# A change to a kernel

A Trainium2 kernel in raw Bass. Each change is traced through the code before it is run; then its result is given, and at the end why.

## The inputs

From the reference program:

~~~python
D_MODEL = 2048
BATCH = 1
SEQ = 256
DEPTH = 2
CHUNK = 64
N_MIXERS = 2
Q_BLOCK = 128
MLA_HEADS = 16
QK_NOPE = 128
QK_ROPE = 64
V_HEAD = 128
Q_LORA = 512
KV_LORA = 512
ROPE_THETA = 10000.0
MLA_QK = QK_NOPE + QK_ROPE
MLA_WIDTH = MLA_HEADS * V_HEAD
MLA_IN = Q_LORA + KV_LORA + QK_ROPE + MLA_WIDTH
ML_HEADS = 8
ML_QK = 128
ML_V = 256
ML_QK_WIDTH = ML_HEADS * ML_QK
ML_WIDTH = ML_HEADS * ML_V
CONV_W = 4
ML_IN = 2 * ML_QK_WIDTH + 2 * ML_WIDTH + 2 * ML_HEADS + ML_WIDTH
ALPHA = (2 * DEPTH) ** 0.25
BETA = (8 * DEPTH) ** -0.25
EPS = 1e-6
DEPTH_2 = 1
HEAD_DIM = 128
N_HEADS_A = D_MODEL // 256
N_KV_A = max(1, N_HEADS_A // 4)
N_HEADS_B = D_MODEL // 256
GRID_W = 64
NA_ROWS = 8
NA_COLS = 16
ROPE_AXIS_DIM = HEAD_DIM // 2
D_FF = -(-(8 * D_MODEL) // (3 * 256)) * 256
NORM_EPS = 1e-6
D_IN = sum(IN_SPLITS)
_drawn_inputs = setup_inputs
def setup_inputs(seed=0):
    out = dict(first_inputs(seed))
    for name, value in second_inputs(seed + 1).items():
        if name != "x":
            out[name + "_2"] = value
    return out
def setup_inputs(seed=0):
    import zlib
    import numpy as np
    out = dict(_drawn_inputs(seed))
    spreads = {}
    factors = {'mla_q_norm': 8.0,
     'mla_kv_norm': 8.0,
     'ml_conv_b': 8.0,
     'ml_head_norm': 8.0,
     'b_ada_2': 3.21,
     'norm1_w_2': 8.0,
     'q_norm_w_2': 8.0,
     'k_norm_w_2': 8.0,
     'nat_rpb_2': 8.0,
     'norm2_w_2': 3.644}
    for name, (base, spread) in spreads.items():
        noise = np.random.default_rng([zlib.crc32(name.encode()), seed]).standard_normal(out[name].shape)
        drawn = base * np.exp(spread * noise) if base else spread * noise
        out[name] = __import__('jax').numpy.asarray(drawn.astype(out[name].dtype))
    for name, factor in factors.items():
        out[name] = (out[name] * factor).astype(out[name].dtype)
    return out
~~~

## The kernel

This version passes the check below. Parts that the changes do not touch are left out, as marked.

~~~python
from contextlib import ExitStack
import concourse.bass as bass
from concourse import mybir
import numpy as np
ALU = mybir.AluOpType
ACT = mybir.ActivationFunctionType
AX_X = mybir.AxisListType.X
F32 = mybir.dt.float32
F32R = mybir.dt.float32r
I32 = mybir.dt.int32
P = 128
SEQ = 256
TOK = SEQ // P
D = 2048
KD = D // P
COLS = 1024
HALF = 512
RING = 4
# ... lines 19 to 26 left out
N_A, N_KV, HD = 8, 2, 128
GRID_W, NA_COLS, REL_R, REL_C = 64, 16, 6, 31
HD_SCALE = float(HD) ** -0.5
D_FF = 5632
KF = D_FF // P
FFN_PASSES = D_FF // HALF
# ... lines 33 to 43 left out
B_Z = B_C + 16
B_QN = B_Z + 32
B_QR = B_QN + 8
B_KN = B_QR + 4
B_V = B_KN + 8
B_MO = B_V + 8
B_CONV = B_MO + 32
B_VOZ = B_CONV + 32
B_LO = B_VOZ + 96
B_QA = B_LO + 32
# ... lines 54 to 58 left out
B_WO = B_MERGE + 96
B_FFN = B_WO + 32
B_DOWN = B_FFN + 16 * FFN_PASSES
# ... lines 62 to 73 stand in the diff
SPLIT_BASE = {}
_total = {"act": 0, "dve": 0, "split": 0, "taps": 0, "product": 0}
# ... lines 76 to 83 left out
    SPLIT_BASE[_name] = _total[_kind]
# ... lines 85 to 95 left out
for _p in range(FFN_PASSES):
    LAST_BLOCK[f"ffn{_p}"] = B_FFN + 16 * (_p + 1)
BANKS_BEFORE = {_name: 4 * _n for _n, _name in enumerate(
    ("cT", "x1Ta", "x1Tb", "yTa", "yTb", "hTa", "hTb", "mTa", "mTb", "h2Ta", "h2Tb"))}
TURN_COUNT = {}
# ... lines 101 to 110 stand in the diff
N_UNITS = sum(ADA_BESIDE.values()) // KD
def two_block_kernel(nc, positions, x, xT, pack, const, gate_b, qk_norm, rpbT, mla_w_in, mla_w_qb, mla_w_kvb,
# ... lines 113 to 116 left out
    with ExitStack() as ctx:
        def at(name, kb, shape, dt=F32):
            return nc.alloc_sbuf_tensor_at(name, shape, dt, offset=BASE + int(kb * K))
# ... lines 120 to 124 left out
        XH = at("XH", 48, [P, KD, SEQ], F32R)
        XL = at("XL", 64, [P, KD, SEQ], F32R)
        X = at("X", 80, [P, TOK, D])
# ... lines 128 to 141 left out
        CH = at("CH", 184, [P, 8, SEQ], F32R)
        CL = at("CL", 192, [P, 8, SEQ], F32R)
# ... lines 144 to 161 left out
        h_norm = at("h_norm", 160, [P, TOK, D])
# ... lines 163 to 165 left out
        qaT = at("qaT", 144, [P, N_A, SEQ])
# ... lines 167 to 175 left out
        kaT = at("kaT", 180, [P, N_KV, SEQ])
# ... lines 177 to 181 left out
        FH = at("FH", 112, [P, KF, SEQ], F32R)
        FL = at("FL", 156, [P, KF, SEQ], F32R)
        xsq = at("xsq", 64, [P, 2 * TOK, COLS])
        g2_row = at("g2_row", 96, [P, D])
        final_row = at("final_row", 56, [P, D])
        tmp = at("tmp", 200, [P, COLS])
        ident = at("ident", 204, [P, P])
# ... lines 189 to 211 left out
        sin_t = at("sin_t", 108.5, [P, TOK, 32])
        pos_i = at("pos_i", 108.75, [P, TOK], I32)
        pos_f = at("pos_f", 108.78125, [P, TOK])
        inv_freq = at("inv_freq", 108.8125, [P, 32])
        gate_bias = at("gate_bias", 128.25, [64, 1])
        gi = at("gi", 129, [8, SEQ])
        gf = at("gf", 130, [8, SEQ])
        ge = at("ge", 131, [8, SEQ])
        gF = at("gF", 132, [8, SEQ])
        gM = at("gM", 133, [8, SEQ])
# ... lines 222 to 235 left out
        ps = ctx.enter_context(nc.psum_tensor("ps", [P, 8 * HALF], F32))
# ... lines 237 to 239 left out
        tiles_turned = sem("tiles_turned")
        turn_done = sem("turn_done")
        tile_split = sem("tile_split")
        taps_done = sem("taps_done")
        product_done = sem("product_done")
        freed_sem = {"act": sem("act_freed"), "dve": sem("dve_freed"), "split": tile_split, "taps": taps_done,
# ... lines 246 to 252 left out
        def ev(name):
            if name not in events:
                events[name] = sem("e_" + name)
            return events[name]
# ... lines 257 to 271 left out
        def grp(name):
            return GROUP[name] * 4 * HALF
        def T(name, tok, w=COLS):
# ... lines 275 to 280 left out
        def acc_part(u):
            vec, part = u // 4, (u % 4) * HALF
# ... lines 283 to 285 left out
        flat = "p a b -> p (a b)"
# ... lines 287 to 290 left out
        def _(sp):
            def rows(w, k):
                return w[bass.ds(k * P, P), :] if not isinstance(k, int) else w[k * P:(k + 1) * P, :]
            def stream(n0, nb, source):
                first = 0
                if n0 == 0:
                    for j in range(RING):
                        dst, src = source(j, j)
# ... lines 299 to 301 left out
                    first = 1
                with sp.Fori(first, nb // RING) as g:
                    for j in range(RING):
                        dst, src = source(RING * g + j, j)
# ... lines 306 to 309 left out
            def head_cols(w, per, h0, nh, off, width):
                def source(k, j):
                    src = rows(w, k).rearrange("p (h e) -> p h e", e=per)[:, h0:h0 + nh, off:off + width]
# ... lines 313 to 340 left out
            def two_rows(k, j):
                src = pairs[k] if isinstance(k, int) \
# ... lines 343 to 354 left out
            with sp.Fori(0, FFN_PASSES) as q:
                with sp.Fori(0, KD // RING) as g:
                    for j in range(RING):
                        for part, mat in enumerate((w_gate[0], w_up[0])):
                            sp.wait_ge(lo_ready, 16 * q + (RING * g + (B_FFN + j - RING + 1)))
# ... lines 360 to 364 left out
            for tok in range(TOK):
                for q in range(2):
                    sp.wait_ge(ev(f"result{q}"), tok + 1)
                    sp.dma_start(out[0, tok * P:(tok + 1) * P, q * COLS:(q + 1) * COLS],
                                 X[:, tok, q * COLS:(q + 1) * COLS]).then_inc(ev("stored"), 16)
            sp.wait_ge(ev("stored"), 64)
        @block.gpsimd
        def _(pool):
            def load(name, dst, src):
                pool.dma_start(dst, src).then_inc(ev(name), 16)
# ... lines 375 to 379 left out
            def ada_units(u0, u1):
                def four(u, g, wait):
                    for j in range(RING):
                        if wait:
                            pool.wait_ge(ada_used, 16 * u + (RING * g + (j - RING + 1)))
                        pool.dma_start(ada_raw[:, j, :],
                                       w_ada[0][bass.ds((RING * g + j) * P, P), bass.ds(u * HALF, HALF)]) \
                            .then_inc(ada_landed[j], 16)
                if u0 == 0:
                    four(0, 0, False)
                    with pool.Fori(1, KD // RING) as g:
                        four(0, g, True)
                    u0 = 1
                with pool.Fori(u0, u1) as u:
                    with pool.Fori(0, KD // RING) as g:
                        four(u, g, True)
# ... lines 396 to 399 left out
            load("pack", pk[:, :], pack)
            load("ident", ident[:, :], cst("ident"))
            load("pos", pos_i[:, :], positions)
            load("inv_freq", inv_freq[:, :], cst("inv_freq"))
            init_acc(0, acc_s[:, :, :].rearrange(flat), 0, 2 * D, 1)
            pool.wait_ge(block_done, 8)
            load("small1", small_raw[:, :, :],
                 mla_w_in[0][:, 2 * LORA:2 * LORA + ROPE].rearrange("(k p) n -> p k n", p=P))
            load("x", X[:, :, :], x[0].rearrange("(a p) n -> p a n", p=P))
            ada_units(0, 4)
# ... lines 410 to 417 left out
            for half in range(2):
                load("small2", small_raw[:, :, 32 * half:32 * half + 8],
                     ml_w_in[0][:, 6144 + 8 * half:6152 + 8 * half].rearrange("(k p) n -> p k n", p=P))
            init_acc(1, acc_g[:, :], 2 * D, D, 2)
            ada_units(5, 7)
            pool.wait_ge(*complete("gates"))
            for half in range(2):
# ... lines 425 to 431 stand in the diff
            load("tables2", cos2[:, :, :].rearrange(flat), cst("cos"))
            load("tables2", sin2[:, :, :].rearrange(flat), cst("sin"))
# ... lines 434 to 438 left out
            pool.wait_ge(ev("rel_zero"), 1)
# ... lines 440 to 445 stand in the diff
            pool.wait_ge(*complete("g1"))
# ... lines 447 to 451 left out
        def _(act):
# ... lines 453 to 462 left out
            def first4(n0):
                for j in range(RING):
                    hi_block(n0 + j, j, landed(n0 + j, j))
# ... lines 466 to 470 left out
            def rest(n0, nb, g0=1):
                c0 = landed(n0, 0)
                with act.Fori(g0, nb // RING) as g:
                    for j in range(RING):
                        hi_block(RING * g + (n0 + j), j, 16 * g + c0)
            def rest_blocks(n0, b0, b1, before=lambda b: None):
                for b in range(b0, b1):
                    before(b)
                    hi_block(n0 + b, b % RING, landed(n0 + b, b % RING))
# ... lines 480 to 482 left out
            def bank_turned(name, n):
                act.wait_ge(tiles_turned, BANKS_BEFORE[name] + n + 1)
# ... lines 485 to 494 left out
            def whole(name, dst, scale=1.0, width=4 * HALF):
                g = turn(name)
                src = ps[:, g:g + width]
                (nc.scalar.mul(dst, src, scale) if scale != 1.0 else nc.scalar.copy(dst, src)) \
                    .then_inc(freed_sem["act"], 1)
            def operand_part(names, part, event, gain, shift):
                name = names[part]
                g = grp(name)
                for k in range(8):
                    kk = 8 * part + k
# ... lines 505 to 515 stand in the diff
                    act.wait_ge(ev(event), 2 * q + tok + 1)
                    nc.scalar.activation(scratch(tok, q), X[:, tok, q * COLS:(q + 1) * COLS], ACT.Square,
                                         accum_out=ss[:, 2 * q + tok:2 * q + tok + 1]).then_inc(ev("x_squares"), 1)
            def rms_tile(n, squares):
                act.wait_ge(ev("x_squares"), squares)
                act.wait_ge(ev("rms"), n)
                nc.scalar.mul(h_norm[:, 0, :], X[:, 0, :], ry[:, 0:1]).then_inc(ev("h_normed"), 1)
            def attention(S, units, pr, prT, nm, rs, keys, H):
                for i in range(units + 6):
# ... lines 525 to 540 left out
                    if i >= 6 and i % 2 == 0:
                        h = (i - 6) // 2
                        act.wait_ge(S["backed"], h + 1)
                        nc.scalar.copy(H(h), ps[:, bank(S, 7):bank(S, 7) + SEQ]).then_inc(S["hi"], 1)
            for q in range(4):
                act.wait_ge(ev(f"xT{q}"), 16)
                nc.scalar.copy(XH[:, 4 * q:4 * q + 4, :], xT_raw[:, 4 * q:4 * q + 4, :]).then_inc(ev("x_hi"), 1)
# ... lines 548 to 600 left out
            def norm_first(half):
                xs = X[:, 0, half * COLS:(half + 1) * COLS]
                nc.scalar.activation(xs, xs, ACT.Identity, scale=ry[:, 0:1], bias=shift_col[:, 0:1]) \
                  .then_inc(ev("normed0"), 1)
# ... lines 605 to 630 left out
            turn("mlk")
            rest_blocks(B_VOZ, 4, 16, conv_before(1))
# ... lines 633 to 642 stand in the diff
            nc.scalar.activation(gF[:, :], gF[:, :], ACT.Exp, scale=-1.0).then_inc(ev("exp_m"), 1)
            first4(B_VOZ + 32)
# ... lines 645 to 670 left out
            for name, k0, b0, b1 in (("yTa", 0, 3, 8), ("yTb", 8, 8, 16)):
                for k in range(8):
# ... lines 673 to 675 left out
                    nc.scalar.mul(XH[:, k0 + k, :], ps[:, o:o + SEQ], col("head_norm", k0 + k)).then_inc(M2["hi"], 1)
# ... lines 677 to 753 left out
            for j in range(2):
                hi_block(B_FFN + j, j, landed(B_FFN + j, j))
            rms_tile(3, 5)
# ... lines 757 to 763 stand in the diff
                g = turn(f"ffn{p}")
                nc.scalar.activation(tmp[:, :].rearrange("p (t n) -> p t n", t=TOK), gate_up(g)[:, :, 0, :],
# ... lines 766 to 774 left out
            for p in range(FFN_PASSES):
# ... lines 776 to 778 left out
                rest_blocks(n0, 4, 8)
                ffn_hi(p)
# ... lines 781 to 787 stand in the diff
            rest(B_DOWN + KF, KF, g0=2)
            act.wait_ge(ev("x4_weighted"), 2)
            for tok in range(TOK):
                half_squares(1, "x4", lambda t, q: xsq[:, 2 * t + q, :], (tok,))
                act.wait_ge(ev("rms"), 5 + tok)
                nc.scalar.mul(X[:, tok, 0:COLS], X[:, tok, 0:COLS], ry[:, tok:tok + 1]).then_inc(ev("result0"), 1)
        @block.vector
        def _(dve):
# ... lines 796 to 804 left out
            def lo_block(n, j):
                dve.wait_ge(hi_ready, n + 1)
                nc.vector.tensor_tensor(lo[:, j, :], raw[:, j, :], hi[:, j, :].bitcast(F32), ALU.subtract) \
                  .then_inc(lo_ready, 1)
# ... lines 809 to 818 left out
            def first4(n0):
                for j in range(RING):
                    lo_block(n0 + j, j)
# ... lines 822 to 824 left out
            def rest(n0, nb, name=None, hooks=(), g0=1):
                if name not in ADA_BESIDE and not hooks:
                    with dve.Fori(g0, nb // RING) as g:
                        for j in range(RING):
                            lo_block(RING * g + (n0 + j), j)
                    return
                rest_blocks(n0, RING, nb, nb, name, hooks)
            def rest_blocks(n0, b0, b1, nb, name=None, hooks=(), before=lambda b: None, beside=None):
                name, start = beside or (name, 0)
                nb -= start
                count = ADA_BESIDE.get(name, 0)
                for b in range(b0, b1):
                    before(b)
                    lo_block(n0 + b, b % RING)
                    done = b - start - RING
                    for m in range(count * done // (nb - RING), count * (done + 1) // (nb - RING)):
                        ada_block((ADA_FIRST[name] + m) // KD, (ADA_FIRST[name] + m) % KD)
                    if done < len(hooks):
                        hooks[done]()
# ... lines 844 to 849 left out
            def rsqrt(n, scale, src, event=None, at=0):
# ... lines 851 to 854 left out
                for _i in range(3):
# ... lines 856 to 858 left out
                    if event is not None and _i == 2:
                        rms_done[0] += 1
                        ins.then_inc(event, 1)
                        dve.wait_ge(event, rms_done[0])
# ... lines 863 to 887 left out
            def last_residual(name, tok):
# ... lines 889 to 900 left out
                for n in (2, 3):
                    mark(nc.vector.bn_stats(st[:, tok, n, :], X[:, tok, n * HALF:(n + 1) * HALF]))
# ... lines 903 to 916 stand in the diff
                inverse = {}
                for i in range(units + 6):
# ... lines 919 to 954 left out
            for q in range(4):
                dve.wait_ge(ev("x_hi"), q + 1)
                nc.vector.tensor_tensor(XL[:, 4 * q:4 * q + 4, :], xT_raw[:, 4 * q:4 * q + 4, :],
                                        XH[:, 4 * q:4 * q + 4, :].bitcast(F32), ALU.subtract).then_inc(ev("x_lo"), 1)
# ... lines 959 to 971 left out
            src = ang
            for part in range(4):
# ... lines 974 to 980 left out
                src = rot
# ... lines 982 to 1052 left out
            def quarter(name, tok, c, event):
                dve.wait_ge(*event)
                for cc in c:
# ... lines 1056 to 1062 left out
                    else:
                        link(ins)
# ... lines 1065 to 1071 stand in the diff
                mark(nc.vector.bn_aggr(mvar[:, tok, :], st[:, tok, :, :]))
            after(own[0])
            rsqrt(2, 1.0, mvar[:, :, 1])
            nc.vector.scalar_tensor_tensor(out=shift_col[:, 0:1], in0=mvar[:, 0, 0:1], scalar=-1.0, in1=ry[:, 0:1],
                                           op0=ALU.mult, op1=ALU.mult).then_inc(ev("shift_col"), 1)
            for half in range(2):
# ... lines 1078 to 1084 stand in the diff
                    if i == 0:
                        dve.wait_ge(ev("rows0"), 32)
                        dve.wait_ge(*complete("x1Tb"))
                        dve.wait_ge(ev("normed0"), 2)
                    if i == 2:
                        dve.wait_ge(ev("normed1"), 2)
# ... lines 1091 to 1126 left out
            dve.wait_ge(ev("gate_bias"), 32)
            mark(nc.vector.tensor_scalar(gi[:, :], ps[0:8, g:g + SEQ], gate_bias[0:8, :], None, ALU.add))
            free(nc.vector.tensor_scalar(gf[:, :], ps[32:40, g:g + SEQ], gate_bias[32:40, :], None, ALU.add))
            dve.wait_ge(freed_sem["dve"], FREED["gates"][1])
# ... lines 1131 to 1140 stand in the diff
            mark(nc.vector.tensor_scalar(ge[:, :], gM[:, :], -1.0, None, ALU.mult))
            nc.vector.tensor_tensor(gF[:, :], gF[:, :], gM[:, :], ALU.add).then_inc(ev("stabiliser"), 1)
# ... lines 1143 to 1223 left out
            def split_y(name, k0):
                for k in range(8):
                    dve.wait_ge(M2["hi"], k0 + (k | 1) + 1)
                    o = grp(name) + k * SEQ
                    nc.vector.scalar_tensor_tensor(out=XL[:, k0 + k, :], in0=ps[:, o:o + SEQ],
                                                   scalar=col("head_norm", k0 + k),
                                                   in1=XH[:, k0 + k, :].bitcast(F32), op0=ALU.mult, op1=ALU.subtract) \
                      .then_inc(tile_split, 1)
# ... lines 1232 to 1242 left out
            def modulation(name, norm):
                g = turn(name)
                mark(nc.vector.tensor_copy(mods[:, 0, :], ps[:, g:g + 16]))
# ... lines 1246 to 1252 stand in the diff
            def rms_token(tok, n_squares, src):
                dve.wait_ge(ev("x_squares"), n_squares)
                if src is None:
                    src = ss[:, 4 + tok:5 + tok]
                    link(nc.vector.tensor_tensor(src, ss[:, tok:tok + 1], ss[:, 2 + tok:3 + tok], ALU.add))
                rsqrt(1, 1.0 / D, src, ev("rms"), at=tok)
            def normalise_second(n):
                dve.wait_ge(ev("h_normed"), n)
                for half in range(2):
                    cols_ = slice(half * COLS, (half + 1) * COLS)
                    nc.vector.tensor_scalar(h_norm[:, 1, cols_], X[:, 1, cols_], ry[:, 1:2], None, ALU.mult) \
                      .then_inc(ev("h_normed"), 1)
# ... lines 1265 to 1273 left out
            last_residual("lo1", 1)
            rms_token(0, 1, ss[:, 0:1])
# ... lines 1276 to 1281 stand in the diff
            split_operand(1, "h_full", B_QA)
            rest_blocks(B_QA, 8, 16, 16, "qa")
# ... lines 1284 to 1300 left out
            def rope_heads(x, heads, tok, event):
# ... lines 1302 to 1314 left out
                def sums():
                    mark(nc.vector.tensor_tensor(x0, t[0], t[1], ALU.subtract))
                    nc.vector.tensor_tensor(x1, t[2], t[3], ALU.add).then_inc(ev(event), 1)
                    roped[0] += 1
                    dve.wait_ge(ev(event), roped[0])
                return [products, products2, sums]
            def wait_tables():
                dve.wait_ge(ev("tables2"), 64)
                dve.wait_ge(freed_sem["act"], FREED["qa"][1])
# ... lines 1324 to 1392 left out
            for name in ("mTa", "mTb"):
                g = grp(name)
                for k in range(4):
                    k0 = (8 if name == "mTb" else 0) + 2 * k
                    dve.wait_ge(ev("m_hi"), k0 // 2 + 1)
                    nc.vector.tensor_tensor(XL[:, k0:k0 + 2, :].rearrange(flat), ps[:, g + k * HALF:g + (k + 1) * HALF],
                                            XH[:, k0:k0 + 2, :].rearrange(flat).bitcast(F32), ALU.subtract) \
                      .then_inc(tile_split, 1)
# ... lines 1401 to 1404 left out
            def gated_token(name, q, tok, row, event):
# ... lines 1406 to 1412 left out
                nc.vector.tensor_tensor(xs, xs, tmp[:, :], ALU.add).then_inc(ev(event), 1)
                dve.wait_ge(ev(event), 2 * q + tok + 1)
# ... lines 1415 to 1420 left out
            dve.wait_ge(freed_sem["act"], FREED["g1"][1])
# ... lines 1422 to 1426 left out
            turn("wo1")
# ... lines 1428 to 1433 stand in the diff
                up = gate_up(grp(f"ffn{p}"))[:, :, 1, :]
                t = tmp[:, :].rearrange("p (t n) -> p t n", t=TOK)
                dve.wait_ge(ev("ffn_silu"), p + 1)
                nc.vector.tensor_tensor(t, t, up, ALU.mult).then_inc(ev("ffn_product"), 1)
            def ffn_lo(p):
                g = grp(f"ffn{p}")
                dve.wait_ge(ev("ffn_hi"), p + 1)
                nc.vector.tensor_tensor(FL[:, 4 * p:4 * p + 4, :].rearrange(flat), ps[:, g:g + COLS],
                                        FH[:, 4 * p:4 * p + 4, :].rearrange(flat).bitcast(F32),
                                        ALU.subtract).then_inc(product_done, 1)
# ... lines 1444 to 1446 left out
            for p in range(FFN_PASSES):
                n0 = B_FFN + 16 * (p + 1)
# ... lines 1449 to 1457 stand in the diff
            rest_blocks(B_DOWN + KF, 4, 8, KF)
# ... lines 1459 to 1477 left out
        def _(pe):
            mm = nc.tensor.matmul
            def start(name):
                if LAST_IN_GROUP[name] is not None:
                    kind, n = FREED[LAST_IN_GROUP[name]]
                    pe.wait_ge(freed_sem[kind], n)
                return grp(name)
            def done(ins):
                ins.then_inc(turn_done, 1)
            def token_major(name, n0, nb, H, L, need=None, width=COLS, per_block=1, blocks=None,
                            then=lambda b: None, half_done=False):
                b0, b1 = blocks or (0, nb)
                g = start(name) if b0 == 0 else grp(name)
                def part(b, sub, tok, cs=None):
                    k = b * per_block + sub
                    xh, xl = (m[:, k, tok * P:(tok + 1) * P] for m in (H, L))
                    for x, w, first in ((xh, hi, k == 0), (xh, lo, False), (xl, hi, False)):
                        for c in cs or range(COLS // per_block // HALF):
                            o = g + (2 * tok + c) * HALF
                            c0 = (sub + c) * HALF
                            ins = mm(ps[:, o:o + HALF], x, w[:, b % RING, c0:c0 + HALF], start=first,
                                     stop=(k == nb * per_block - 1 and x is xl), skip_group_check=True)
                    return ins
                for b in range(b0, b1 - RING if half_done else b1):
                    pe.wait_ge(lo_ready, n0 + b + 1)
                    for sub in range(per_block):
                        if need is not None:
                            pe.wait_ge(*need(b * per_block + sub))
                        for tok in range(TOK):
                            ins = part(b, sub, tok)
                    ins.then_inc(block_done, 1)
                    then(b)
                if half_done:
                    for b in range(b1 - RING, b1):
                        pe.wait_ge(lo_ready, n0 + b + 1)
                        if need is not None:
                            pe.wait_ge(*need(b))
                        ins = part(b, 0, 0)
                    ins.then_inc(ev(name + "_half"), 1)
                    if half_done == "quarters":
                        for b in range(b1 - RING, b1):
                            ins = part(b, 0, 1, (0,))
                        ins.then_inc(ev(name + "_three"), 1)
                    for b in range(b1 - RING, b1):
                        part(b, 0, 1, (1,) if half_done == "quarters" else None).then_inc(block_done, 1)
            def feature_block(g, k, j, H, L, first, last):
                for m in range(8):
                    for w, x, lead in ((hi, H, True), (hi, L, False), (lo, H, False)):
                        o = g + m * SEQ
# ... lines 1527 to 1539 stand in the diff
                        for j in range(RING):
                            pe.wait_ge(lo_ready, RING * gg + (n0 + j + 1))
                            feature_block(g, RING * gg + j, j, lambda k: H[:, bass.ds(k, 1), :].rearrange(flat),
                                          lambda k: L[:, bass.ds(k, 1), :].rearrange(flat), False, True)
# ... lines 1544 to 1552 left out
            def transposes(name, tiles, waits={}):
                g = start(name)
                for n, (o, src) in enumerate(tiles):
                    if n in waits:
                        pe.wait_ge(*waits[n])
                    ins = nc.tensor.transpose(ps[0:src.shape[1], g + o:g + o + P], src, ident[:, :])
                    if name in BANKS_BEFORE and n % 4 == 3:
# ... lines 1560 to 1574 stand in the diff
            def attention(S, units, pr, prT, yt, keys, operands, values):
                for i in range(units + 6):
# ... lines 1577 to 1622 left out
            pe.wait_ge(ev("ident"), 16)
# ... lines 1624 to 1628 left out
            token_major("z1", B_Z + 16, 16, XH, XL)
            transposes("cT", operand_tiles(c_tok, 0))
# ... lines 1631 to 1641 stand in the diff
            for q in range(2):
# ... lines 1643 to 1648 left out
                return [(qT[:, h, t], kT[:, h, 0:nk]), (qrT[r0:r0 + ROPE, h // 2, t], krT[r0:r0 + ROPE, 0:nk])]
            attention(A1, 32, prob, probT, y_tok, lambda u: P * (1 + u % 2), mla_operands,
# ... lines 1651 to 1671 stand in the diff
                                 skip_group_check=True)
                done(ins)
            def prepare_heads():
                pe.wait_ge(freed_sem["act"], FREED["mo_1"][1])
# ... lines 1676 to 1683 left out
            def head_scores(h):
# ... lines 1685 to 1692 left out
                kk, qq = qkT[:, h, 1, :], qkT[:, h, 0, :]
# ... lines 1694 to 1723 left out
            token_major("lo0", B_LO, 16, XH, XL, y_tiles, blocks=(0, 6))
            pe.wait_ge(M2["y"], 16)
            transposes("yTb", operand_tiles(oz, 8))
            token_major("lo0", B_LO, 16, XH, XL, y_tiles, blocks=(6, 16))
            token_major("lo1", B_LO + 16, 16, XH, XL, half_done=True)
            def ada_row(name, units):
                g = start(name)
                pe.wait_ge(ada_used, 16 * units)
                for n in range(4):
                    ins = mm(ps[:, g + n * HALF:g + (n + 1) * HALF], ones[:, :], acc_g[:, n * HALF:(n + 1) * HALF],
                             start=True, stop=True, skip_group_check=True)
                done(ins)
            pe.wait_ge(ev("toep_r"), 1)
            pe.wait_ge(ev("rel_parts"), 1)
            for name, kc0, kc1 in (("biasa", 0, 40), ("biasb", 40, GRID_W)):
                g = start(name)
                for kc in range(kc0, kc1):
                    o = g + (kc - kc0) // 10 * HALF + (kc - kc0) % 10 * N_A * REL_R
                    c0 = GRID_W - 1 - kc
# ... lines 1743 to 1751 stand in the diff
            token_major("qa", B_QA, 16, XH, XL, h_tiles, blocks=(5, 16))
# ... lines 1753 to 1760 left out
            pe.wait_ge(freed_sem["act"], FREED["kaT"][1])
# ... lines 1762 to 1779 left out
            token_major("wo0", B_WO, 16, XH, XL, m_tiles, blocks=(0, 5))
            pe.wait_ge(ev("merged"), 4)
# ... lines 1782 to 1790 stand in the diff
                for f in range(4):
                    for tok in range(TOK):
                        o = g + f * SEQ + tok * P
                        ins = nc.tensor.transpose(ps[:, o:o + P], tmp[:, tok * HALF + f * P:tok * HALF + (f + 1) * P],
                                                  ident[:, :])
# ... lines 1796 to 1810 stand in the diff
    def put(name, value, rows=P):
# ... lines 1812 to 1821 left out
    for half in range(2):
# ... lines 1823 to 1826 left out
    tok = np.arange(SEQ)
# ... lines 1828 to 1868 left out
~~~

## The check

Each version is built for the chip and then run in the instruction-level simulator with its race detector on. The run must end, and the outputs must be finite and agree with the reference within bounds. A version can fail by a data race, a semaphore race, a deadlock, NaN or inf, wrong values, a read of memory that it has not written, or a refusal by the build. The simulator fills memory that was never written with NaN and refuses most reads of bytes that still belong to an earlier tile.

## Change 1, to the kernel above

~~~diff
--- before.py
+++ after.py
@@ -62,12 +62,12 @@
 TURN_PLAN = (
     "c:dve z0:act kr:act krt@0:act z1@1:act cT:split8 krT:act qn0@1:act qn1:act qr:act kn0:dve kn1:act qrT:dve "
     "v0:act v1:act mo0@1:dve mo1:dve "
-    "x1Ta@1:split4 mlq:taps8 x1Tb:split4 mlk@1:taps8 mv0:act gates:dve mv1@1:act mo_0:act mo_1:act mz0:act mz1@0:act "
+    "x1Ta@1:split5 mlq:taps8 x1Tb:split4 mlk@1:taps8 mv0:act gates:dve mv1@1:act mo_0:act mo_1:act mz0:act mz1@0:act "
     "yTa:split8 lo0:dve yTb:split8 lo1@1:dve "
-    "biasa:act biasb:act ada1:dve hTa@1:split4 qa:act hTb:split4 kva@1:act qb:act kb:act vb:act g1:act qaT:act kaT:act "
+    "biasa:act biasb:act ada1:dve hTa@1:split5 qa:act hTb:split4 kva@1:act qb:act kb:act vb:act g1:act qaT:act kaT:act "
     "ga0@0:act ga1:act gb0:act gb1:act oa0:dve ob0:dve oa1:dve ob1:dve mTa:split4 wo0:dve mTb:split4 wo1@0:dve "
-    "g2:act ada2:dve h2Ta:split4 ffn0:product1 h2Tb:split4 ffn1@1:product1").split() \
-    + [f"ffn{i}:product1" for i in range(2, FFN_PASSES)] + ["down0:dve", "down1:dve"]
+    "ada2@1:dve h2Ta:split5 ffn0:product1 h2Tb@0:split4 ffn1@0:product1").split() \
+    + [f"ffn{i}:product1" for i in range(2, FFN_PASSES)] + ["down0:dve", "g2:act", "down1@1:dve"]
 GROUP = {}
 LAST_IN_GROUP = {}
 FREED = {}
@@ -101,10 +101,12 @@
 for _name in GROUP:
     if _name not in LAST_BLOCK and _name not in BANKS_BEFORE:
         TURN_COUNT[_name] = len(TURN_COUNT) + 1
-ADA_BESIDE = {"z0": 16, "z1": 16, "mo0": 16, "mo1": 16, "mlq": 14, "mlk": 14, "mv0": 16, "mv1": 16, "mo_0": 20,
-              "mo_1": 20, "mz0": 6, "mz1": 6, "lo0": 16,
-              "qa": 16, "kb": 8, "vb": 16, "ga0": 22, "ga1": 22, "gb0": 22, "gb1": 22, "oa0": 6, "ob0": 6, "oa1": 6,
-              "ob1": 6, "wo0": 20, "wo1": 20}
+ADA_BESIDE = {"z0": 16, "z1": 16, "mo0": 16, "mo1": 16, "mlq": 6, "mlk": 12, "mv0": 16, "mv1": 16, "mo_0": 18,
+              "mo_1": 18, "mz0": 6, "mz1": 6, "lo0": 16, "lo1": 14,
+              "qa": 16, "kb": 8, "vb": 16, "ga0": 12, "ga1": 12, "gb0": 12, "gb1": 12, "oa0": 4, "ob0": 4, "oa1": 4,
+              "ob1": 4, "wo0": 12, "wo1": 12}
+for _p in range(1, 9):
+    ADA_BESIDE[f"ffn{_p}"] = 8
 ADA_FIRST = {}
 for _name, _n in ADA_BESIDE.items():
     ADA_FIRST[_name] = sum(ADA_BESIDE[_m] for _m in ADA_FIRST)
@@ -425,7 +427,7 @@
                 load("gate_bias", gate_bias[32 * half:32 * half + 8, :], gate_b[8 * half:8 * half + 8, :])
             load("causal", causal[:, :], cst("causal"))
             load("select", select[:, :, :].rearrange(flat), cst("select", 0, 8))
-            ada_units(7, 12)
+            ada_units(7, 11)
             pool.wait_ge(tile_split, SPLIT_BASE["yTb"] + 8)
             load("rows1", *bcast(row_w[:, :], ln_w[1:2, :]))
             load("rows1", *bcast(row_b[:, :], ln_b[1:2, :]))
@@ -440,6 +442,7 @@
             for part in range(2):
                 load("rel", rel[64 * part:64 * part + 31, :, :], rpbT[:, :, 5:11])
                 load("rel", rel[64 * part + 32:64 * part + 63, :, :], rpbT[:, :, 4:10])
+            ada_units(11, 12)
             pool.wait_ge(*complete("ada1"))
             init_acc(2, acc_s[:, :, :].rearrange(flat), 3 * D, 2 * D, 3)
             ada_units(12, 15)
@@ -505,11 +508,11 @@
                     if k % 2 == 0:
                         bank_turned(name, k // 2)
                     if kk >= 4 and kk % 2 == 0:
-                        act.wait_ge(tile_split, SPLIT_BASE[names[0]] + kk // 2 - 1)
+                        act.wait_ge(tile_split, SPLIT_BASE[names[0]] + kk // 2)
                     ins = nc.scalar.activation(tmp[:, (kk % 4) * SEQ:(kk % 4 + 1) * SEQ],
                                                ps[:, g + k * SEQ:g + (k + 1) * SEQ], ACT.Identity,
                                                scale=gain(kk), bias=shift(kk))
-                    if kk % 2:
+                    if kk % 2 or kk == 0:
                         ins.then_inc(ev(event), 1)
             def half_squares(q, event, scratch, toks=range(TOK)):
                 for tok in toks:
@@ -633,10 +636,10 @@
             def v_out(name, q):
                 each_tok(name, lambda t: mv[:, t, 4 * q:4 * q + 4, 0:ML_V],
                          src=lambda ap: ap.rearrange("p (h e) -> p h e", e=ML_V))
+            first4(B_VOZ + 16)
             act.wait_ge(ev("neg_abs"), 1)
             link(nc.scalar.activation(ge[:, :], ge[:, :], ACT.Exp))
             nc.scalar.activation(ge[:, :], ge[:, :], ACT.Ln, bias=1.0).then_inc(ev("log1p"), 1)
-            first4(B_VOZ + 16)
             v_out("mv0", 0)
             rest(B_VOZ + 16, 16)
             act.wait_ge(ev("stabiliser"), 1)
@@ -757,7 +760,6 @@
             for j in range(2, RING):
                 hi_block(B_FFN + j, j, landed(B_FFN + j, j))
             half_squares(1, "x3", scratch, (1,))
-            whole("g2", g2_row[:, :])
             act.wait_ge(freed_sem["dve"], FREED["ada2"][1])
             operand_part(("h2Ta", "h2Tb"), 0, "h2_full", *modulated)
             def ffn_silu(p):
@@ -781,7 +783,9 @@
                 if p < FFN_PASSES - 1:
                     rest_blocks(n0, 8, 16)
                 else:
-                    rest(n0, KF, g0=2)
+                    rest(n0, 16, g0=2)
+            whole("g2", g2_row[:, :])
+            rest(B_DOWN, KF, g0=4)
             first4(B_DOWN + KF)
             rest_blocks(B_DOWN + KF, 4, 8)
             half_squares(0, "x4", lambda t, q: xsq[:, 2 * t + q, :])
@@ -903,14 +907,13 @@
                 after(own[0])
                 link(nc.vector.bn_aggr(mvar[:, tok, :], st[:, tok, :, :]))
                 rsqrt(1, 1.0, mvar[:, tok, 1:2], at=tok)
-            def split_operand(part, event, n0, first=0):
-                for k in range(8 * part, 8 * part + 8, 2):
-                    if part == 0:
-                        for j in range(first if k == 0 else k // 2, k // 2 + 1):
-                            lo_block(n0 + j, j)
-                    src = tmp[:, (k % 4) * SEQ:(k % 4 + 2) * SEQ]
-                    h, l = (m[:, k:k + 2, :].rearrange(flat) for m in (XH, XL))
-                    dve.wait_ge(ev(event), k // 2 + 1)
+            def split_operand(part, event, n0):
+                for k, n in ((0, 1), (1, 1), (2, 2), (4, 2), (6, 2)) if part == 0 else ((k, 2) for k in range(8, 16, 2)):
+                    if part == 0 and k > 1:
+                        lo_block(n0 + k // 2, k // 2)
+                    src = tmp[:, (k % 4) * SEQ:(k % 4 + n) * SEQ]
+                    h, l = (m[:, k:k + n, :].rearrange(flat) for m in (XH, XL))
+                    dve.wait_ge(ev(event), (k + n) // 2 + 1)
                     link(nc.vector.tensor_copy(h, src))
                     nc.vector.tensor_tensor(l, src, h.bitcast(F32), ALU.subtract).then_inc(tile_split, 1)
             def attention(S, units, nm, rs, ri, yt, keys, prepare, gate, H, L):
@@ -1065,7 +1068,6 @@
                     mark(nc.vector.bn_stats(st[:, tok, 2 + cc, :], xs))
             quarter("mo1", 0, (0, 1), (ev("mo1_half"), 1))
             quarter("mo1", 1, (0,), (ev("mo1_three"), 1))
-            lo_block(B_CONV, 0)
             quarter("mo1", 1, (1,), complete("mo1"))
             after(own[0])
             for tok in range(TOK):
@@ -1078,7 +1080,8 @@
                 xs = X[:, 1, half * COLS:(half + 1) * COLS]
                 nc.vector.tensor_scalar(xs, xs, mvar[:, 1, 0:1], ry[:, 1:2], ALU.subtract, ALU.mult) \
                   .then_inc(ev("normed1"), 1)
-            split_operand(0, "x1_full", B_CONV, first=1)
+            lo_block(B_CONV, 0)
+            split_operand(0, "x1_full", B_CONV)
             def x1_rows(i):
                 def do():
                     tok = i // 2
@@ -1131,10 +1134,10 @@
             link(nc.vector.tensor_scalar(ge[:, :], gf[:, :], -1.0, None, ALU.mult))
             nc.vector.tensor_tensor(ge[:, :], ge[:, :], gf[:, :], ALU.min).then_inc(ev("neg_abs"), 1)
             link(nc.vector.memset(gM[:, :], 1.0))
+            first4(B_VOZ + 16)
             dve.wait_ge(ev("log1p"), 1)
             link(nc.vector.scalar_tensor_tensor(out=gf[:, :], in0=gf[:, :], scalar=0.0, in1=ge[:, :], op0=ALU.min,
                                                 op1=ALU.subtract))
-            first4(B_VOZ + 16)
             link(nc.vector.tensor_tensor_scan(gF[:, :], gM[:, :], gf[:, :], 0.0, ALU.mult, ALU.add))
             link(nc.vector.tensor_tensor(gi[:, :], gi[:, :], gF[:, :], ALU.subtract))
             link(nc.vector.tensor_tensor_scan(gM[:, :], gi[:, :], gi[:, :], 0.0, ALU.max, ALU.max))
@@ -1246,7 +1249,7 @@
                 o = PACK[norm][0]
                 free(nc.vector.scalar_tensor_tensor(out=A_col[:, :], in0=ps[:, g + 16:g + 32], scalar=1.0,
                                                     in1=pk[:, o:o + 16], op0=ALU.add, op1=ALU.mult))
-            rest(B_LO + 16, 16)
+            rest(B_LO + 16, 16, "lo1")
             dve.wait_ge(ev("rel_hi"), 1)
             nc.vector.tensor_tensor(rel_parts[64:, :, :], rel[64:, :, :], rel_parts[64:, :, :].bitcast(F32),
                                     ALU.subtract).then_inc(ev("rel_parts"), 1)
@@ -1276,6 +1279,7 @@
             x2_rows(1)
             rms_token(1, 2, ss[:, 1:2])
             normalise_second(1)
+            lo_block(B_QA, 0)
             modulation("ada1", "norm1")
             split_operand(0, "h_full", B_QA)
             rest_blocks(B_QA, 4, 8, 16, "qa")
@@ -1428,6 +1432,7 @@
             gated_token("wo1", 1, 1, g_row, "x3")
             rms_token(1, 6, None)
             normalise_second(4)
+            lo_block(B_FFN, 0)
             modulation("ada2", "norm2")
             split_operand(0, "h2_full", B_FFN)
             def ffn_product(p):
@@ -1449,9 +1454,12 @@
                 nb = 16 if p < FFN_PASSES - 1 else KF
                 first4(n0)
                 ffn_product(p)
-                rest_blocks(n0, 4, 8, nb)
+                rest_blocks(n0, 4, 8, nb, f"ffn{p + 1}")
                 ffn_lo(p)
-                rest(n0, nb, g0=2)
+                if p < 8:
+                    rest_blocks(n0, 8, 16, 16, f"ffn{p + 1}")
+                else:
+                    rest(n0, nb, g0=2)
             first4(B_DOWN + KF)
             dve.wait_ge(freed_sem["act"], FREED["g2"][1])
             gated_residual("down0", 0, g2_row, "x4")
@@ -1527,13 +1535,13 @@
                         ins = mm(ps[:, o:o + SEQ], w[:, j, m * P:(m + 1) * P], x(k),
                                  start=first and lead and m % 2 == 0, stop=last and w is lo, skip_group_check=True)
                 ins.then_inc(block_done, 1)
-            def feature_major(name, n0, nb, H, L, need=None, per=1, blocks=None):
+            def feature_major(name, n0, nb, H, L, need=None, blocks=None):
                 b0, b1 = blocks or (0, RING)
                 g = start(name) if b0 == 0 else grp(name)
                 for b in range(b0, b1):
                     pe.wait_ge(lo_ready, n0 + b + 1)
                     if need is not None:
-                        pe.wait_ge(need[0], need[1] + b // per + 1)
+                        pe.wait_ge(*need(b))
                     feature_block(g, b, b % RING, lambda k: H[:, k, :], lambda k: L[:, k, :], b == 0, b == nb - 1)
                 if nb > RING and blocks is None:
                     with pe.Fori(1, nb // RING) as gg:
@@ -1560,15 +1568,18 @@
                         ins.then_inc(tiles_turned, 1)
                 if name not in BANKS_BEFORE:
                     done(ins)
-            def turn_first(name, src, ready):
-                g = start(name)
-                for tok in range(TOK):
-                    pe.wait_ge(*ready[tok])
-                    for k in range(8):
-                        o = g + k * SEQ + tok * P
-                        ins = nc.tensor.transpose(ps[:, o:o + P], src[:, tok, k * P:(k + 1) * P], ident[:, :])
-                        if tok == TOK - 1 and k % 2:
-                            ins.then_inc(tiles_turned, 1)
+            def turn_first(name, src, ready, order):
+                g = grp(name)
+                ends = order[3::4] if order[0][1] != order[1][1] else order[1::2] if order[0][1] == TOK - 1 else ()
+                for k, tok in order:
+                    if k == 0:
+                        pe.wait_ge(*ready[tok])
+                    o = g + k * SEQ + tok * P
+                    ins = nc.tensor.transpose(ps[:, o:o + P], src[:, tok, k * P:(k + 1) * P], ident[:, :])
+                    if (k, tok) in ends:
+                        ins.then_inc(tiles_turned, 1)
+            def chunks_ready(name):
+                return lambda k: (tile_split, SPLIT_BASE[name] + (k + 1 if k < 2 else k // 2 + 2))
             def operand_tiles(src, k0):
                 return [(k * SEQ + tok * P, src[:, tok, (k0 + k) * P:(k0 + k + 1) * P])
                         for k in range(8) for tok in range(TOK)]
@@ -1631,11 +1642,11 @@
             pe.wait_ge(ev("k_roped"), 1)
             transposes("krT", [(tok * P, krr_tok[:, tok].rearrange(flat)) for tok in range(TOK)])
             for q in range(2):
-                feature_major(f"qn{q}", B_QN + 4 * q, 4, CH, CL, (tile_split, 0))
+                feature_major(f"qn{q}", B_QN + 4 * q, 4, CH, CL, lambda k: (tile_split, k + 1))
             token_major("qr", B_QR, 4, CH, CL)
             CHv, CLv = CH[:, 4:8, :], CL[:, 4:8, :]
             for q in range(2):
-                feature_major(f"kn{q}", B_KN + 4 * q, 4, CHv, CLv, (tile_split, 4))
+                feature_major(f"kn{q}", B_KN + 4 * q, 4, CHv, CLv, lambda k: (tile_split, k + 5))
             pe.wait_ge(ev("q_roped"), 2)
             transposes("qrT", [(k * SEQ + tok * P, qrr_tok[:, tok, 2 * k:2 * k + 2, :].rearrange(flat))
                                for k in range(8) for tok in range(TOK)])
@@ -1651,21 +1662,24 @@
                       lambda u, t: v_tok[:, t, (u // 2) * P:(u // 2 + 1) * P])
             token_major("mo0", B_MO, 16, XH, XL, lambda k: (A1["lo"], k + 1))
             token_major("mo1", B_MO + 16, 16, XH, XL, half_done="quarters")
-            turn_first("x1Ta", X, [(ev("normed0"), 1), (ev("normed1"), 1)])
-            x1_tiles = (tile_split, SPLIT_BASE["x1Ta"])
-            feature_major("mlq", B_CONV, 16, XH, XL, x1_tiles, 2, blocks=(0, 5))
+            start("x1Ta")
+            turn_first("x1Ta", X, [(ev("normed0"), 1), (ev("normed1"), 1)], [(k, t) for k in range(8) for t in (1, 0)])
+            x1_tiles = chunks_ready("x1Ta")
+            feature_major("mlq", B_CONV, 16, XH, XL, x1_tiles, blocks=(0, 5))
             pe.wait_ge(ev("normed0"), 2)
             pe.wait_ge(ev("normed1"), 2)
             transposes("x1Tb", operand_tiles(X, 8))
-            feature_major("mlq", B_CONV, 16, XH, XL, x1_tiles, 2, blocks=(5, 16))
+            feature_major("mlq", B_CONV, 16, XH, XL, x1_tiles, blocks=(5, 16))
             feature_major("mlk", B_CONV + 16, 16, XH, XL)
             token_major("mv0", B_VOZ, 16, XH, XL, then=lambda b: small_linear("gates", 40, 2) if b == 13 else None)
             for n, name in enumerate(("mv1", "mo_0", "mo_1")):
                 token_major(name, B_VOZ + 16 * (n + 1), 16, XH, XL)
-            def ada_columns(name, units):
+            def ada_columns(name, units, between):
                 g = start(name)
                 pe.wait_ge(ada_used, 16 * units)
                 for vec in range(2):
+                    if vec:
+                        between()
                     for k in range(KD):
                         o = g + 16 * vec + k
                         ins = mm(ps[:, o:o + 1], acc_s[:, vec, k * P:(k + 1) * P], ones[:, 0:1], start=True, stop=True,
@@ -1743,9 +1757,11 @@
                     ins = mm(ps[:, o:o + N_A * REL_R], toep_r[:, c0:c0 + P],
                              rel_parts[:, :, :].rearrange(flat), start=True, stop=True, skip_group_check=True)
                 done(ins)
-            ada_columns("ada1", 8)
-            turn_first("hTa", h_norm, [(ev("h_normed"), 1), (ev("h_normed"), 2)])
-            h_tiles = lambda k: (tile_split, SPLIT_BASE["hTa"] + k // 2 + 1)
+            h_ready = [(ev("h_normed"), 1), (ev("h_normed"), 2)]
+            first_token, second_token = ([(k, tok) for k in range(8)] for tok in range(TOK))
+            ada_columns("ada1", 8, lambda: (start("hTa"), turn_first("hTa", h_norm, h_ready, first_token)))
+            turn_first("hTa", h_norm, h_ready, second_token)
+            h_tiles = chunks_ready("hTa")
             token_major("qa", B_QA, 16, XH, XL, h_tiles, blocks=(0, 5))
             pe.wait_ge(ev("h_normed"), 3)
             transposes("hTb", operand_tiles(h_norm, 8))
@@ -1782,9 +1798,9 @@
             transposes("mTb", operand_tiles(merged, 8))
             token_major("wo0", B_WO, 16, XH, XL, m_tiles, blocks=(5, 16))
             token_major("wo1", B_WO + 16, 16, XH, XL, half_done=True)
-            ada_row("g2", 24)
-            ada_columns("ada2", 20)
-            turn_first("h2Ta", h_norm, [(ev("h_normed"), 4), (ev("h_normed"), 5)])
+            h2_ready = [(ev("h_normed"), 4), (ev("h_normed"), 5)]
+            ada_columns("ada2", 20, lambda: (start("h2Ta"), turn_first("h2Ta", h_norm, h2_ready, first_token)))
+            turn_first("h2Ta", h_norm, h2_ready, second_token)
             def turn_product(p):
                 pe.wait_ge(ev("ffn_product"), p + 1)
                 g = grp(f"ffn{p}")
@@ -1796,15 +1812,19 @@
                 ins.then_inc(ev("ffn_turned"), 1)
             def product_before(p):
                 return lambda b: turn_product(p - 1) if p and b == 5 else None
-            h2_tiles = lambda k: (tile_split, SPLIT_BASE["h2Ta"] + k // 2 + 1)
+            h2_tiles = chunks_ready("h2Ta")
             token_major("ffn0", B_FFN, 16, XH, XL, h2_tiles, blocks=(0, 5))
             pe.wait_ge(ev("h_normed"), 6)
             transposes("h2Tb", operand_tiles(h_norm, 8))
             token_major("ffn0", B_FFN, 16, XH, XL, h2_tiles, blocks=(5, 16))
             for p in range(1, FFN_PASSES):
                 token_major(f"ffn{p}", B_FFN + 16 * p, 16, XH, XL, then=product_before(p))
-            token_major("down0", B_DOWN, KF, FH, FL, lambda k: (product_done, k // 4 + 1),
-                        then=product_before(FFN_PASSES))
+            def down0_after(b):
+                if b == 5:
+                    turn_product(FFN_PASSES - 1)
+                if b == 12:
+                    ada_row("g2", 24)
+            token_major("down0", B_DOWN, KF, FH, FL, lambda k: (product_done, k // 4 + 1), then=down0_after)
             token_major("down1", B_DOWN + KF, KF, FH, FL, half_done=True)
 def shape_constants():
     c = np.zeros((P, N_CONST), np.float32)
~~~

### Trace

1. Hunks in order.
 - TURN_PLAN: x1Ta, hTa and h2Ta become split5. ada2 moves to group 1, h2Tb and ffn1 to group 0. g2 moves between down0 and down1, and down1 is @1.
 - ADA_BESIDE: new counts, with lo1 and ffn1 to ffn8 added.
 - Pool: unit 11 is loaded after the `rel` loads.
 - operand_part: new `tile_split` threshold and an extra event increment at kk 0.
 - ACT and DVE: `first4(B_VOZ + 16)` moves earlier.
 - ACT: `whole("g2")` moves behind block 15 of down0, and `rest` is split there.
 - split_operand: five pieces. `lo_block` 0 is moved for CONV, QA and FFN.
 - DVE: lo1 and ffn blocks carry ada work.
 - PE: `need` becomes a function. turn_first takes an order. ada_columns gets `between`. ada_row("g2") moves into down0.

2. Groups. wo1 is 0, ada2 is 1, h2Ta is 0 and ffn0 is 1. h2Tb and ffn1 are 0, ffn2 is 1, and so on to ffn10 at 1. The default is taken as the other group, since the parser is left out. Then down0 is 0, g2 is 1 and down1 is 1. h2Ta's first token is turned between the two halves of ada2, in the other four banks. `start("h2Ta")` waits for wo1 to be freed by DVE. h2Tb lands beside ffn0 in the other group. turn_product(10) and g2 write group 1 while down0 accumulates in group 0. No accumulation bank is shared.

3. Do event counts and splits match? ACT increments at kk 0, 1, 3, 5, 7, ..., 15, giving 1, 2, 3, 4, 5, ..., 9. DVE waits `(k + n) // 2 + 1`: (0,1) gives 1, (1,1) gives 2, (2,2) gives 3, (6,2) gives 5, (8,2) gives 6 and (14,2) gives 9. Each names the increment of the piece's last chunk.

4. tmp has four slots. kk 4 rewrites slots 0 and 1 after `kk // 2` = 2 splits, so chunks 0 and 1 are both read. kk 6 waits for 3 (chunks 2, 3), kk 8 for 4, kk 12 for 6 (chunks 8, 9) and kk 14 for 7. The increment sits on the subtract, behind the linked copy. The old `-1` would have been one short with five pieces, and it is gone.

5. chunks_ready: k=0 needs base+1, k=1 base+2, k=2 and 3 base+3, k=7 base+5, k=8 base+6 and k=15 base+9. The pieces number 5+4, so k=15 meets the last one. cT changes only in form: `k + 1` and `k + 5` equal the old sums. The pool's wait on `SPLIT_BASE["yTb"] + 8` is symbolic and follows the totals.

6. turn_first. The x1Ta order is (0,1),(0,0),(1,1),(1,0). The tokens differ, so ends is `order[3::4]`: (1,0),(3,0),(5,0),(7,0). Each closes one bank of two chunks for both tokens, four increments in all. For hTa the first token gives `()`, and the second gives (1,1),(3,1),(5,1),(7,1), again four. The waits at k==0 fire once per token. ACT cannot read a bank early, as `bank_turned` needs these increments. The second hTa call uses `grp`, with `start` already run in `between`.

7. Can `between` deadlock? PE now needs h_normed 4 before ada2 is done. ACT runs `rms_tile(3,5)` before its wait on FREED["ada2"], and DVE reaches normalise_second(4) before modulation. For ada1, DVE likewise normalises before modulation. The ACT lines there are left out. The new `lo_block(B_QA, 0)` ahead of modulation needs hi block B_QA from ACT. For FFN the printed `hi_block(B_FFN + j, ...)` for j 0, 1 precedes it. For QA that is not visible.

8. TURN_COUNT. ada2 now precedes g2 in the plan and on PE, so the `turn_done` numbers agree. g2 is the last act-freed entry, and down1's start waits for it in group 1. DVE waits for FREED["g2"] before gated_residual.

9. Ada totals: 64 (z, mo), +18 (mlq, mlk) = 82, +32 = 114, +36 = 150, +12 = 162, +16 = 178, +14 (lo1) = 192. Then qa, kb and vb bring 232, ga and gb 280, oa and ob 296, wo 320, ffn 384. ada1 needs 128, g1 192, ada2 320 and g2 384. Unit 12 into acc_s still begins with qa. For an ffn, 8 blocks over 12: done 0 to 3 gives m 0 and 1, done 4 to 11 gives 2 to 7, so all eight run. At p=8 the name ffn9 has count 0.

10. Unit 11 is blocks 176 to 191. lo0 covers 162 to 177, so DVE needs 176 and 177 at b=15 (done 11, m 14 and 15), after `lo_block` 15. Pool issues unit 11 behind tile_split yTb, rows1, rel_zero and the rel loads. Could that cycle? The yTb split must precede lo0's later blocks for PE, and PE can finish lo0 because its last lo block comes before the ada wait. Who raises rel_zero is left out. A DVE memset after lo0 would hang, while a pool memset would not. The printed lines do not show a cycle. Unit 10's last loads wait for ada_used 172, which lo0 reaches.

11. Gates. ACT `first4` needs mv0 blocks 12 to 15 done. PE gets there without ACT's exp, since gates, started after b=13, waits only for the mlk taps and `small_lo`. DVE raises neg_abs before its own first4, and ACT runs first4 before log1p in the same order as DVE. After neg_abs, ge is read on DVE only after log1p. gf is written again only after that wait too.

12. down0. ACT has hi blocks 0 to 15, then waits for g2. PE issues ada_row after b=12, needing lo_ready 13, ada_used 384 (done in DVE's p=7 trip) and product_done 11. ffn_lo(10) follows turn_product at b=5 and lo blocks up to 7. All of these come without g2. ACT then resumes with g0=4, blocks 16 to 43. 44/4 is 11 trips, so the range is complete.

13. Lifetimes. ada_raw (8 KiB) and acc_g (8 KiB) now live into FFN, and acc_g until down0's b=12. FH covers 112 to 156 and FL 156 to 200. The offsets of ada_raw and acc_g are left out. Only 96 to 112 is outside, with g2_row at 96. An alias of g2_row over ada_raw would be safe, as g2_row is now written after ada_used 384. That fits the moved evacuation, yet it is unproven here.

14. Operands: the one-chunk copy is [P, 256] on both sides, fp32 in SBUF, with float32r output as before. No new rule is touched. The Trainium skill's PSUM page makes each `start=True` clear only bits of its own bank. The ada columns never accumulate, and the transposes between them lie in other banks.

15. Weighing: every printed count closes. The riskiest new access is the tmp reuse with split pieces, closed by `SPLIT_BASE[names[0]] + kk // 2`. What remains open is unit 11 behind rel_zero, a possible hang, and the acc_g and ada_raw placement, a possible race. Neither is shown by a printed line, so the forecast is a pass.

Verdict before the run: it passes the check (chance of passing: 75 in 100).

### Result

The version deadlocked.

~~~text
DeadlockException: Deadlock detected!
simulate(): machine quiescent with 15 timeline(s) still parked — deadlock:
  Core 0: DVE waits for PL, PL waits for DVE.
  The program has branches, so an instruction said to be still to come may never run.
  Core 0: DVE is stuck at I-7200 (TensorScalarPtr, kernel.py:1131): e_gate_bias (Sem176) is 0 and must be >= 32. P
~~~

## Trying a fix

DVE waits at line 1131 for `e_gate_bias` 32 while it is 0; the Pool entry is cut. Pool issues both `gate_bias` loads after `ada_units(5, 7)`, whose last block waits for `ada_used` 16*6 + 12 = 108. DVE has done 64 + 6 + 12 + 16 = 98 by the end of mv0, and mv1 comes after that wait. Pool is likely parked at 99. The old mlq and mlk counts, 14 each, gave exactly 108; the new 6 and 12 lose ten. Ten blocks must return before gates: mv0 takes them from mo_0 and mo_1, keeping the light mlq and mlk. Holding unit 6 back would leave mv0 without its blocks 96 and 97. Likewise lo0 asks for 176 and 177 behind `rel_zero`; moving two to lo1 removes that dependence.

~~~diff
--- before.py
+++ after.py
@@ -102,6 +102,6 @@
     if _name not in LAST_BLOCK and _name not in BANKS_BEFORE:
         TURN_COUNT[_name] = len(TURN_COUNT) + 1
-ADA_BESIDE = {"z0": 16, "z1": 16, "mo0": 16, "mo1": 16, "mlq": 6, "mlk": 12, "mv0": 16, "mv1": 16, "mo_0": 18,
-              "mo_1": 18, "mz0": 6, "mz1": 6, "lo0": 16, "lo1": 14,
+ADA_BESIDE = {"z0": 16, "z1": 16, "mo0": 16, "mo1": 16, "mlq": 6, "mlk": 12, "mv0": 26, "mv1": 16, "mo_0": 13,
+              "mo_1": 13, "mz0": 6, "mz1": 6, "lo0": 14, "lo1": 16,
               "qa": 16, "kb": 8, "vb": 16, "ga0": 12, "ga1": 12, "gb0": 12, "gb1": 12, "oa0": 4, "ob0": 4, "oa1": 4,
               "ob1": 4, "wo0": 12, "wo1": 12}
~~~

mv0 now ends at 108, which releases Pool's last unit 6 load and then `gate_bias`. mv1 again covers 108 to 123, mo_1 still ends at 150, lo0 at 176 and lo1 at 192, so the total stays 384. Unit 10 needs 172, which lo0 reaches. The remaining risk is what the deadlock hid: left-out Pool loads behind later units, or the placement of `acc_g` and `ada_raw` once FFN writes FH and FL. A pass is more likely than not. Chance of passing: 66 in 100.

The patched version passed the check.

The run confirms that the deadlock is gone; the patched version was not run on a chip. The ten moved blocks cure it, and mv0 now carries 26. That DVE runs all of mv0's blocks before its `gate_bias` wait stands in left-out lines; the pass agrees with it. "Ten blocks must return" is too strong: Pool could wait for gates and issue `gate_bias` ahead of unit 6. Holding unit 6 until gates need not starve mv0 either: gates follows block 13, and 96 and 97 are taken at block 15. That order was not run. The lo0 move guesses at left-out `rel_zero` lines and stays unproven.

## Why change 1 failed

The rule comes from the code: Pool and DVE each issue in order, so a load queued behind the ring's refills needs its reader's earlier work to free them. Before the change, 14 + 14 blocks beside mlq and mlk brought the sum to exactly what the last refill needs, with no slack. A chip would hang too, as the Trainium skill's page "Debugging Trainium Hangs" says of unsatisfiable semaphore waits.

The trace in hindsight. Step 9 computed the deciding terms, "+18 (mlq, mlk) = 82, +32 = 114", but compared totals only with the PE thresholds and the start of unit 12. It never set the value after mv0, 98, against the 108 that `ada_units(5, 7)` needs. Step 11 closed the gates without looking at `dve.wait_ge(ev("gate_bias"), 32)` or at the pool loads behind that loop, although all of those lines were printed. Step 15's "every printed count closes" is therefore false.

Step 10 made a comparison of this kind, but only for units 10 and 11. Its possible hang at `rel_zero` is not tested by the patched version, since lo0 there takes no block of unit 11. The possible race over the placement of acc_g and ada_raw is not borne out: the patched version changes no offset and passes.

Step 12 has a slip: `act.Fori(4, 11)` makes 7 trips, not 11, though its range, blocks 16 to 43, is right. The totals of step 9 recount correctly.

To carry over. When a table that paces consumption of a ring is re-tuned, take each load queued behind the ring's refill loop. Compare the consumer's running total at its wait for that load with the highest count the refill needs; here 98 against 108.
